# A change to a kernel

A Trainium2 kernel in Tile for eight cores. Each change is traced through the code before it is run; then its result is given, and at the end why.

## The inputs

From the reference program:

~~~python
D_MODEL = 1024
BATCH = 1
SEQ = 512
DEPTH = 2
GRID_W = 64
CTX_LEN = 256
N_MIXERS = 2
N_ATTN_LAYERS = (DEPTH + 1) // 2
N_SSM_LAYERS = DEPTH // 2
HEAD_DIM = 128
N_HEADS = D_MODEL // HEAD_DIM
N_KV_HEADS = 2
KV_REP = N_HEADS // N_KV_HEADS
Q_BLOCK = 128
ROPE_THETA = 10000.0
SSM_GROUP = 16
SSM_GROUPS = D_MODEL // SSM_GROUP
SSM_STATE = 64
STEP_MIN = 1e-3
STEP_MAX = 1e-1
D_FF = 2816
CONV_W = 3
N_MOD = 6
EPS = 1e-6
kernel_name = "hybrid_attn_s5_convffn_dit"
~~~

The reference program's inputs, by name, type and shape, before any split over the cores:

~~~text
x: bfloat16 [1, 512, 1024]
c: bfloat16 [1, 1024]
ctx: bfloat16 [1, 256, 1024]
c_ctx: bfloat16 [1024]
w_mod: bfloat16 [2, 1024, 6144]
b_mod: bfloat16 [2, 6144]
g_pre_mix: bfloat16 [2, 1024]
g_post_mix: bfloat16 [2, 1024]
g_pre_ffn: bfloat16 [2, 1024]
g_post_ffn: bfloat16 [2, 1024]
w_qkv: bfloat16 [1, 1024, 1536]
q_norm_g: bfloat16 [1, 128]
k_norm_g: bfloat16 [1, 128]
w_o: bfloat16 [1, 1024, 1024]
ssm_lambda_re: bfloat16 [1, 2, 64, 64]
ssm_lambda_im: bfloat16 [1, 2, 64, 64]
ssm_log_step: bfloat16 [1, 2, 64]
ssm_b_re: bfloat16 [1, 2, 64, 64, 16]
ssm_b_im: bfloat16 [1, 2, 64, 64, 16]
ssm_c_re: bfloat16 [1, 2, 64, 16, 64]
ssm_c_im: bfloat16 [1, 2, 64, 16, 64]
ssm_d: bfloat16 [1, 1024]
w_glu_a: bfloat16 [1, 1024, 1024]
w_glu_b: bfloat16 [1, 1024, 1024]
w_up: bfloat16 [2, 1024, 5632]
conv_w: bfloat16 [2, 3, 5632]
conv_b: bfloat16 [2, 5632]
w_down: bfloat16 [2, 2816, 1024]
~~~

## The kernel

This version passes the check below.

~~~python
import math
import numpy as np
import concourse.bass as bass
from concourse import mybir
F32 = mybir.dt.float32
F16 = mybir.dt.float16
BF = mybir.dt.bfloat16
I32 = mybir.dt.int32
ACT = mybir.ActivationFunctionType
ALU = mybir.AluOpType
AX = mybir.AxisListType
GROUPS = [list(range(8))]
CORES = ("core_a", "core_b", "hbm")
EPS = 1e-6
KT = 8
NCTX, NLAT = 32, 64
FW = (128, 128, 96)
CTX, LAT = 0, 1
NS = (NCTX, NLAT)
SPECIFIC = (ACT.Exp, ACT.Ln, ACT.Silu, ACT.Tanh, ACT.Sin)
def input_shard_spec():
    return {
        "c": (None, CORES),
        "c_ctx": (CORES,),
        "w_mod": (None, CORES, None),
        "w_down": (None, CORES, None),
        "ssm_lambda_re": (None, None, CORES, None),
        "ssm_lambda_im": (None, None, CORES, None),
        "ssm_log_step": (None, None, CORES),
        "ssm_b_re": (None, None, CORES, None, None),
        "ssm_b_im": (None, None, CORES, None, None),
        "ssm_c_re": (None, None, CORES, None, None),
        "ssm_c_im": (None, None, CORES, None, None),
        "ssm_d": (None, CORES),
    }
def _consts():
    f16 = np.float16
    ident = np.eye(128, dtype=f16)
    rot = np.zeros((128, 128), f16)
    for i in range(64):
        rot[i + 64, i] = -1
        rot[i, i + 64] = 1
    perm = np.zeros((128, 96), f16)
    for q in range(48):
        perm[q if q < 16 else 32 + q - 16, q] = 1
        perm[15 - q if q < 16 else 32 + 31 - (q - 16), 48 + q] = 1
    row = np.repeat(np.arange(8, dtype=np.float32), 64)
    col = np.tile(np.arange(64, dtype=np.float32), 8)
    freq = (np.float32(10000.0) ** (-np.arange(32, dtype=np.float32) / np.float32(32))).astype(np.float32)
    ang = np.concatenate([row[:, None] * freq, col[:, None] * freq], axis=-1).T
    cos = np.concatenate([np.cos(ang)] * 2, 0).astype(f16)
    sin = np.concatenate([np.sin(ang)] * 2, 0).astype(f16)
    c16 = np.concatenate([ident, rot, perm, cos, sin], axis=1)
    pf = np.concatenate([np.arange(18), 15 - np.arange(16), np.arange(48)])
    pb = np.concatenate([17 - np.arange(18), np.arange(16), np.arange(48)])
    c32 = np.concatenate([np.tile(pf[None], (64, 1)), np.tile(pb[None], (64, 1))]).astype(np.float32)
    return np.ascontiguousarray(c16), np.ascontiguousarray(c32)
class K:
    def __init__(self, tc, ins, out):
        self.tc, self.nc, self.ins, self.out = tc, tc.nc, ins, out
        self.phase = []
        self.pre = None
        self.uid = 0
        self.ut = {}
        self.L = None
    def nosync(self, inst, other):
        self.tc.add_manual_dep(
            inst.ins, other.ins.name,
            mybir.DependencyInfo(mybir.DependencyClass.NoSync, mybir.DependencyReason.DATA), reason="order")
    def sync(self, inst, other):
        self.tc.add_manual_dep(
            inst.ins, other.ins.name,
            mybir.DependencyInfo(mybir.DependencyClass.Sync, mybir.DependencyReason.DATA), reason="gate")
    def table(self, name):
        p = self.nc.scalar.preload_act_table_set(name)
        for i in self.phase:
            self.nosync(p, i)
        self.phase = []
        self.pre = p
    def act(self, out, in_, func, **kw):
        i = self.nc.scalar.activation(out, in_, func, **kw)
        if func in SPECIFIC:
            if self.pre is not None:
                self.nosync(i, self.pre)
            self.phase.append(i)
        return i
    def t(self, shape, dt, name, tag=None, pool=None, **kw):
        self.uid += 1
        pool = pool or self.sb
        return pool.tile(shape, dt, name=f"{name}_{self.uid}", tag=tag or f"{name}_{self.uid}", **kw)
    def rt(self, shape, dt, tag, pool=None):
        self.uid += 1
        return (pool or self.rot_pool).tile(shape, dt, name=f"{tag}_{self.uid}", tag=tag, bufs=2)
    def e2(self, shape, dt):
        self.uid += 1
        return self.E.tile(shape, dt, name=f"e2_{self.uid}", tag="e2", bufs=4)
    def ps(self):
        self.uid += 1
        return self.pp.tile([128, 512], F32, name=f"mm_{self.uid}", tag="mm", bufs=3)
    def ps2(self):
        self.uid += 1
        return self.pp.tile([128, 1024], F32, name=f"pair_{self.uid}", tag="pair", bufs=2)
    def psx(self):
        self.uid += 1
        return self.pp.tile([128, 512], F32, name=f"pre_{self.uid}", tag="pre", bufs=1)
    def fill(self, n):
        for _ in range(n):
            if next(self.gen, None) is None:
                break
    def coll(self, out, in_, kind, pat):
        with self.tc.collective(replica_groups=GROUPS, shared_outs=[out], sems=1) as cc:
            (r,) = cc.sems
            i = cc.remote_dma_broadcast_einops(out, in_, remote_sem=r, **{kind: pat})
            cc.wait_inc(r, i, acquire=[out])
    def allgather(self, out, in_):
        self.coll(out, in_, "repeat", "R p f -> S p R f")
    def alltoall(self, out, in_):
        self.coll(out, in_, "rearrange", "R p S f -> S p R f")
    def evac(self, i, out, in_):
        if i % 2 == 0:
            return self.nc.vector.tensor_copy(out, in_)
        return self.act(out, in_, ACT.Identity)
    def run(self):
        tc, nc = self.tc, self.nc
        with tc.sbuf_pool(name="sb", bufs=1) as self.sb, tc.sbuf_pool(name="rot", bufs=2) as self.rot_pool, \
                tc.psum_pool(name="pp", bufs=1) as self.pp:
          with tc.sbuf_pool(name="early", bufs=1) as self.E:
            self.setup()
            self.gen = self.ssm_gen()
            self.ssm_angles()
            self.mods()
            self.xnorm()
            self.qkv()
            self.attend()
            self.wo(CTX)
            self.wo(LAT)
          with tc.sbuf_pool(name="late", bufs=1, reuse_waits="tile") as self.L:
            self.mod_send(1, 0, 6, self.wm1)
            self.table("silu_and_others")
            self.ffn_up(0, CTX)
            self.ffn_up(0, LAT)
            self.mod_finish()
            self.table("natural_log_exp_and_others")
            self.ffn_down(0, CTX)
            self.ffn_down(0, LAT)
            self.fill(1000)
            for s in (CTX, LAT):
                self.ffn_end(0, s)
            self.table("silu_and_others")
            self.ssm()
            self.table("natural_log_exp_and_others")
            self.glu_end()
            self.table("silu_and_others")
            self.ffn_up(1, LAT)
            self.table("natural_log_exp_and_others")
            self.ffn_down(1, LAT)
            self.ffn_end(1, LAT)
    def load(self, out, in_, gate=None):
        d = self.nc.sync.dma_start(out=out, in_=in_)
        if gate is not None:
            self.sync(d, gate)
        return d
    def setup(self):
        nc, ins, t = self.nc, self.ins, self.t
        self.pid = pid = nc.sync.partition_id()
        n16, n32 = _consts()
        k16, k32 = nc.inline_tensor(n16, name="k16"), nc.inline_tensor(n32, name="k32")
        self.H = H = (slice(0, 64), slice(64, 128))
        self.lst = t([128, 8], BF, "lst")
        self.lam = t([128, 2, 8], BF, "lam")
        for d in range(2):
            self.load(self.lst[H[d], :], ins["ssm_log_step"][0][d:d + 1, :].to_broadcast([64, 8]))
        for i, nm in enumerate(("ssm_lambda_re", "ssm_lambda_im")):
            for d in range(2):
                self.load(self.lam[H[d], i, :], ins[nm][0][d].rearrange("g n -> n g"))
        self.c32 = t([128, n32.shape[1]], F32, "c32", pool=self.E)
        self.load(self.c32[:], k32[:])
        self.cvec = t([128, 2], BF, "cvec")
        self.load(self.cvec[:, 0:1], ins["c_ctx"].rearrange("(p f) -> p f", f=1))
        self.load(self.cvec[:, 1:2], ins["c"].rearrange("o (p f) -> p (o f)", f=1))
        wm0 = self.wm0 = t([128, 6144], BF, "wm0", tag="wm")
        self.load(wm0[:, 0:2048], ins["w_mod"][0][:, 0:2048])
        self.xt = []
        for i in range(6):
            x = t([128, 1024], BF, "xt", pool=self.E)
            src = ins["ctx"][0] if i < 2 else ins["x"][0]
            r = i if i < 2 else i - 2
            self.load(x[:], src[128 * r:128 * r + 128, :])
            self.xt.append(x)
            if i == 0:
                self.c16 = t([128, 352], F16, "c16")
                self.load(self.c16[:], k16[:, 0:352])
                vr1 = t([96, 128], BF, "vr1", pool=self.E)
                self.load(vr1[:], ins["b_mod"].rearrange("l (m p) -> (l m) p", p=128))
                vr2 = t([67, 128], BF, "vr2", pool=self.E)
                for j, nm in enumerate(("g_pre_mix", "g_post_mix", "g_pre_ffn", "g_post_ffn")):
                    self.load(vr2[16 * j:16 * j + 16, :], ins[nm].rearrange("l (k p) -> (l k) p", p=128))
                for j, nm in enumerate(("q_norm_g", "k_norm_g", "ssm_d")):
                    self.load(vr2[64 + j:65 + j, :], ins[nm][:, :])
        self.ident, self.rotm, self.perm = (self.c16[:, a:b] for a, b in ((0, 128), (128, 256), (256, 352)))
        self.rope = t([128, 1024], F16, "rope", pool=self.E)
        self.cos, self.sin = self.rope[:, 0:512], self.rope[:, 512:1024]
        self.k16 = k16
        self.ones = t([128, 128], BF, "ones")
        nc.vector.memset(self.ones[:], 1.0)
        self.eps = t([128, 2], F32, "eps")
        nc.vector.memset(self.eps[:, 0:1], EPS)
        nc.vector.memset(self.eps[:, 1:2], 4 * EPS)
        self.vr1, self.vr2 = vr1, vr2
    def columns(self):
        nc, t = self.nc, self.t
        self.bT = t([128, 2, 6, 8], F32, "bT")
        p = self.ps()
        nc.tensor.matmul(p[:, 0:96], lhsT=self.vr1[:], rhs=self.ident[0:96, 0:96], start=True, stop=True)
        nc.vector.tensor_copy(self.bT[:].rearrange("p l m k -> p (l m k)"), p[:, 0:96])
        self.gT = t([128, 67], F32, "gT")
        p = self.ps()
        nc.tensor.matmul(p[:, 0:67], lhsT=self.vr2[:], rhs=self.ident[0:67, 0:67], start=True, stop=True)
        nc.vector.tensor_copy(self.gT[:], p[:, 0:67])
        self.gq = t([128, 2], F32, "gq")
        nc.vector.tensor_scalar(self.gq[:, 0:1], self.gT[:, 64:65], 128 ** -0.5, None, ALU.mult)
        nc.vector.tensor_copy(self.gq[:, 1:2], self.gT[:, 65:66])
        self.gd = self.gT[:, 66:67]
    def g(self, kind, l):
        o = 16 * kind + 8 * l
        return self.gT[:, o:o + 8]
    def bulk(self, gate):
        nc, ins, t, pid, H = self.nc, self.ins, self.t, self.pid, self.H
        self.wqkv = t([128, KT, 3, 128], BF, "wqkv", tag="e6", pool=self.E)
        wq = ins["w_qkv"][0].rearrange("(k p) n -> p k n", p=128)
        kv = (pid // 4) * 128
        for i, o in ((1, kv + 1024), (0, pid * 128), (2, kv + 1280)):
            self.load(self.wqkv[:, :, i, :], wq[:, :, bass.ds(o, 128)], gate)
        self.load(self.rope[:], self.k16[:, 352:], gate)
        self.load(self.wm0[:, 2048:6144], ins["w_mod"][0][:, 2048:6144], gate)
        self.raw = t([128, 2, 8, 16], BF, "raw")
        self.crow = t([128, 2, 2, 64], BF, "crow")
        for i in range(2):
            for d in range(2):
                self.load(self.raw[H[d], i], ins[("ssm_b_re", "ssm_b_im")[i]][0][d].rearrange("g n c -> n g c"), gate)
                self.load(self.crow[:, i, d, :], ins[("ssm_c_re", "ssm_c_im")[i]][0][d].rearrange("g c n -> (g c) n"), gate)
        xo = t([96, 1024], BF, "xo", pool=self.E)
        self.xo = [xo[64:96, :], xo[0:64, :]]
        for s, nm in ((CTX, "ctx"), (LAT, "x")):
            self.load(self.xo[s], ins[nm][0][bass.ds(pid * NS[s], NS[s]), :], gate)
        self.wo_w = t([128, 8, 1024], BF, "wo", tag="w16")
        src = ins["w_o"][0].rearrange("(k p) n -> p k n", p=128)
        for h in range(2):
            self.load(self.wo_w[:, 4 * h:4 * h + 4], src[:, 4 * h:4 * h + 4], gate)
        self.vr3 = vr3 = t([48, 128], BF, "vr3", pool=self.E)
        nc.gpsimd.memset(vr3[:], 0.0)
        for h in range(2):
            for ft in range(3):
                o, b, w = pid * 352 + (2816 * h + 128 * ft), 24 * h + 8 * ft, FW[ft]
                self.load(vr3[b:b + 6, 0:w], ins["conv_w"].rearrange("l t f -> (l t) f")[:, bass.ds(o, w)], gate)
                self.load(vr3[b + 6:b + 8, 0:w], ins["conv_b"][:, bass.ds(o, w)], gate)
        self.wu, self.wd = [], []
        self.load_ffn(0, gate)
        self.wm1 = self.t([128, 6144], BF, "wm1", tag="wm")
        self.load(self.wm1[:], ins["w_mod"][1], gate)
    def load_ffn(self, l, gate):
        ins, t, pid = self.ins, self.t, self.pid
        wu = t([128, KT, 2, 352], BF, "wu", tag="wu")
        src = ins["w_up"][l].rearrange("(k p) n -> p k n", p=128)
        for h in (1, 0):
            self.load(wu[:, :, h, :], src[:, :, bass.ds(pid * 352 + 2816 * h, 352)], gate)
        wd = t([128, 3, 1024], BF, "wd", tag="wd")
        self.load(wd[:, 0:2, :], ins["w_down"][l][0:256, :].rearrange("(k p) n -> p k n", p=128), gate)
        self.load(wd[0:96, 2, :], ins["w_down"][l][256:352, :], gate)
        self.wu.append(wu)
        self.wd.append(wd)
    def conv_cols(self):
        nc = self.nc
        self.cv = self.t([128, 48], F32, "cv")
        p = self.psx()
        nc.tensor.matmul(p[:, 0:48], lhsT=self.vr3[:], rhs=self.ident[0:48, 0:48], start=True, stop=True)
        nc.vector.tensor_copy(self.cv[:], p[:, 0:48])
    def mods(self):
        nc, t = self.nc, self.t
        self.table("silu_and_others")
        silu = self.silu = t([128, 2], F16, "silu")
        self.act(silu[:], self.cvec[:], ACT.Silu)
        self.modT = t([128, 2, 2, 6, 8], F32, "modT")
        self.G, self.S, self.PM = {}, {}, {}
        self.bulk(self.mod_send(0, 0, 2, self.wm0))
    def mod_send(self, l, m0, m1, wm):
        nc, t = self.nc, self.t
        nm = m1 - m0
        p = self.psx()
        pv = p[:, 0:nm * 16].rearrange("p (c s) -> p c s", s=2)
        for c in range(nm * 8):
            o = (m0 * 8 + c) * 128
            nc.tensor.matmul(pv[:, c, :], lhsT=wm[:, o:o + 128], rhs=self.silu[:], start=True, stop=True)
        mine = t([128, 2, nm * 8], F32, "modp")
        cp = nc.vector.tensor_copy(mine[:], pv.rearrange("p c s -> p s c"))
        every = t([128, 8, 2 * nm * 8], F32, "mode", tag="mode")
        self.allgather(every[:], mine[:].rearrange("p s c -> p (s c)"))
        self.pend = (l, m0, m1, every)
        return cp
    def mod_finish(self):
        nc, t = self.nc, self.t
        l, m0, m1, every = self.pend
        nm = m1 - m0
        red = t([128, 2, nm, 8], F32, "modr")
        nc.vector.reduce_sum(red[:].rearrange("p s m k -> p (s m k)"), every[:].rearrange("p r f -> p f r"), axis=AX.X)
        for s in range(2):
            nc.vector.tensor_add(self.modT[:, l, s, m0:m1, :], red[:, s], self.bT[:, l, m0:m1, :])
        if m0 <= 1 < m1:
            self.pre_vec(l, 0)
        if m0 <= 4 < m1:
            self.pre_vec(l, 1)
        for i, m in ((0, 2), (1, 5)):
            if m0 <= m < m1:
                pm = self.PM[l, i] = t([128, 2, 8], F32, "PM")
                for s in range(2):
                    nc.vector.tensor_mul(pm[:, s], self.modT[:, l, s, m, :], self.g(1 + 2 * i, l))
    def pre_vec(self, l, i):
        nc = self.nc
        g = self.G[l, i] = self.t([128, 2, 8], F32, "G")
        for s in range(2):
            nc.vector.scalar_tensor_tensor(g[:, s], self.modT[:, l, s, 3 * i + 1, :], 1.0, self.g(2 * i, l), ALU.add, ALU.mult)
        self.S[l, i] = self.modT[:, l, :, 3 * i, :]
    def xnorm(self):
        nc, t = self.nc, self.t
        ss = t([128, 6], F32, "ss")
        for i in (0, 1, 2, 3, 4, 5):
            junk = self.e2([128, 1024], BF)
            if i in (0, 2):
                nc.vector.scalar_tensor_tensor(junk[:], self.xt[i][:], 1.0, self.xt[i][:], ALU.mult, ALU.mult, accum_out=ss[:, i:i + 1])
            else:
                self.act(junk[:], self.xt[i][:], ACT.Square, accum_out=ss[:, i:i + 1])
        self.ssm_sin()
        self.table("natural_log_exp_and_others")
        self.columns()
        rs = t([128, 6], F32, "rs")
        dg = t([128, 6, 128], F16, "dg", pool=self.E)
        for a, b in ((0, 2), (2, 6)):
            self.rsqrt(rs[:, a:b], ss[:, a:b], 1.0 / 1024)
            for i in range(a, b):
                nc.vector.tensor_scalar(dg[:, i, :], self.ident, rs[:, i:i + 1], None, ALU.mult)
        self.hT = [t([128, KT, 256], F16, "hTc", tag="ev0"), t([128, KT, 512], F16, "hTl", tag="ev1")]
        self.mod_finish()
        G, S = self.G[0, 0], self.S[0, 0]
        for s, tiles in ((CTX, (0, 1)), (LAT, (2, 3, 4, 5))):
            N = 128 * len(tiles)
            for k in range(KT):
                if k % 2 == 0:
                    p2 = self.ps2()
                p = p2[:, 512 * (k % 2):512 * (k % 2) + 512]
                for j, i in enumerate(tiles):
                    nc.tensor.matmul(p[:, 128 * j:128 * j + 128], lhsT=self.xt[i][:, 128 * k:128 * k + 128], rhs=dg[:, i, :], start=True, stop=True)
                o = self.hT[s][:, k, :]
                if k % 2:
                    self.act(o, p[:, 0:N], ACT.Identity, scale=G[:, s, k:k + 1], bias=S[:, s, k:k + 1])
                else:
                    nc.vector.tensor_scalar(o, p[:, 0:N], G[:, s, k:k + 1], S[:, s, k:k + 1], ALU.mult, ALU.add)
    def own_x(self):
        nc, t = self.nc, self.t
        self.x = []
        for s in range(2):
            n = NS[s]
            p = self.psx()
            for k in range(KT):
                nc.tensor.matmul(p[:, k * n:(k + 1) * n], lhsT=self.xo[s][:, 128 * k:128 * k + 128], rhs=self.ident[(64, 0)[s]:(64, 0)[s] + n, (64, 0)[s]:(64, 0)[s] + n], start=True, stop=True)
            x = t([128, KT * n], F32, "x0", tag="x%d" % s, bufs=2)
            nc.vector.tensor_copy(x[:], p[:, 0:KT * n])
            self.x.append(x)
    def rsqrt(self, out, in_, scale, eps=0):
        P = in_.shape[0]
        w = in_.shape[1]
        ln = self.e2([P, w], F32) if w >= 256 else self.rt([P, w], F32, "ln%d" % w)
        self.act(ln[:], in_, ACT.Ln, scale=scale, bias=self.eps[0:P, eps:eps + 1])
        return self.act(out, ln[:], ACT.Exp, scale=-0.5)
    def qkv(self):
        nc, t = self.nc, self.t
        self.qT, self.kT = [None, None], [None, None]
        self.v = t([128, 6, 128], BF, "v", pool=self.E)
        def proj(s, which, p):
            N = 8 * NS[s]
            for k in range(KT):
                nc.tensor.matmul(p[:, 0:N], lhsT=self.wqkv[:, k, which, :], rhs=self.hT[s][:, k, :], start=(k == 0), stop=(k == KT - 1))
        def values(tiles):
            p = self.ps()
            for j, i in enumerate(tiles):
                h, c = (self.hT[0], i) if i < 2 else (self.hT[1], i - 2)
                for k in range(KT):
                    nc.tensor.matmul(p[:, 128 * j:128 * j + 128], lhsT=h[:, k, 128 * c:128 * c + 128], rhs=self.wqkv[:, k, 2, :], start=(k == 0), stop=(k == KT - 1))
            self.act(self.v[:, tiles[0]:tiles[-1] + 1, :].rearrange("p a b -> p (a b)"), p[:, 0:128 * len(tiles)], ACT.Identity)
        def square(p):
            sq = self.rt([128, 512], BF, "sq", self.E)
            self.act(sq[:], p, ACT.Square)
            return sq
        def stat(sq):
            p2 = self.ps()
            nc.tensor.matmul(p2[:], lhsT=self.ones[:], rhs=sq[:], start=True, stop=True)
            rb = self.e2([128, 512], F32)
            self.rsqrt(rb[:], p2[:], 1.0 / 128)
            return rb
        def norm(p, which, rb, N):
            qn = t([128, N], F16, "qn", pool=self.E)
            nc.vector.scalar_tensor_tensor(qn[:], p, self.gq[:, which:which + 1], rb, ALU.mult, ALU.mult)
            return qn
        def rope(qn):
            p3 = self.ps()
            nc.tensor.matmul(p3[:], lhsT=self.rotm, rhs=qn[:], start=True, stop=True)
            a = self.rt([128, 512], F16, "ra", self.E)
            b = self.rt([128, 512], F16, "rbb", self.E)
            nc.vector.tensor_mul(a[:], qn[:], self.cos)
            nc.vector.tensor_mul(b[:], p3[:], self.sin)
            q = t([128, 512], F16, "qr", pool=self.E)
            nc.vector.tensor_add(q[:], a[:], b[:])
            return q
        pc, pl = self.ps2(), self.ps2()
        proj(CTX, 1, pc[:, 0:256])
        proj(CTX, 0, pc[:, 256:512])
        sc = square(pc[:, 0:512])
        proj(LAT, 1, pl[:, 0:512])
        sk = square(pl[:, 0:512])
        rc = stat(sc)
        proj(LAT, 0, pl[:, 512:1024])
        sq = square(pl[:, 512:1024])
        self.kT[CTX] = norm(pc[:, 0:256], 1, rc[:, 0:256], 256)
        self.qT[CTX] = norm(pc[:, 256:512], 0, rc[:, 256:512], 256)
        rk = stat(sk)
        kn = norm(pl[:, 0:512], 1, rk[:], 512)
        values((0, 1))
        rq = stat(sq)
        qn = norm(pl[:, 512:1024], 0, rq[:], 512)
        self.kT[LAT] = rope(kn)
        values((2, 3, 4, 5))
        self.qT[LAT] = rope(qn)
        self.mod_send(0, 2, 6, self.wm0)
        self.own_x()
    def attend(self):
        nc, t = self.nc, self.t
        send = [t([128, 8, n], BF, "os", pool=self.E) for n in NS]
        self.orecv = [t([128, 8, n], BF, "or") for n in NS]
        tiles = [(CTX, 0), (CTX, 1), (LAT, 0), (LAT, 1), (LAT, 2), (LAT, 3)]
        st = {}
        def scores(i):
            s, qt = tiles[i]
            q = self.qT[s][:, 128 * qt:128 * qt + 128]
            p = self.ps2()
            nc.tensor.matmul(p[:, 256:512], lhsT=q, rhs=self.kT[CTX][:], start=True, stop=True)
            e = 512
            if s == LAT:
                nc.tensor.matmul(p[:, 512:1024], lhsT=q, rhs=self.kT[LAT][:], start=True, stop=True)
                e = 1024
            m = self.rt([128, 3], F32, "mx", self.E)
            nc.vector.tensor_reduce(m[:, 0:1], p[:, 256:e], axis=AX.X, op=ALU.max, negate=True)
            pr = self.rt([128, 768], F16, "pr", self.E)
            self.act(pr[:, 0:e - 256], p[:, 256:e], ACT.Exp, bias=m[:, 0:1], accum_out=m[:, 1:2])
            st[i] = [pr, m, (e - 256) // 128]
        def turn(i):
            pr, m, nk = st[i]
            nc.vector.reciprocal(m[:, 2:3], m[:, 1:2])
            dg = self.rt([128, 128], F16, "dgp", self.E)
            nc.vector.tensor_scalar(dg[:], self.ident, m[:, 2:3], None, ALU.mult)
            pT = self.rt([128, 6, 128], F16, "pT", self.E)
            for a, b in ((0, 2), (2, 6)):
                if a >= nk:
                    break
                p = self.ps()
                for kt in range(a, b):
                    nc.tensor.matmul(p[:, 128 * (kt - a):128 * (kt - a) + 128], lhsT=pr[:, 128 * kt:128 * kt + 128], rhs=dg[:], start=True, stop=True)
                self.evac(0 if a == 0 else 1, pT[:, a:b, :].rearrange("p a b -> p (a b)"), p[:, 0:128 * (b - a)])
            st[i].append(pT)
        def mix(i):
            s, qt = tiles[i]
            n = NS[s]
            pT, nk = st[i][3], st[i][2]
            p = self.ps()
            for kt in range(nk):
                nc.tensor.matmul(p[:, 0:128], lhsT=self.v[:, kt, :], rhs=pT[:, kt, :], start=(kt == 0), stop=(kt == nk - 1))
            nd = 128 // n
            self.act(send[s][:, nd * qt:nd * qt + nd, :].rearrange("p a b -> p (a b)"), p[:, 0:128], ACT.Identity)
            if i in (1, 5):
                self.alltoall(self.orecv[s][:], send[s][:])
        for i in range(8):
            if i < 6:
                scores(i)
            if 1 <= i < 7:
                turn(i - 1)
            if i >= 2:
                mix(i - 2)
    def wo(self, s):
        nc = self.nc
        n = NS[s]
        p = self.ps()
        for m in range(8):
            for k in range(KT):
                nc.tensor.matmul(p[:, m * n:(m + 1) * n], lhsT=self.wo_w[:, k, 128 * m:128 * m + 128], rhs=self.orecv[s][:, k, :], start=(k == 0), stop=(k == KT - 1))
        if s == CTX:
            self.mod_finish()
            self.conv_cols()
            self.ev = [None, None]
        self.boundary(s, p[:, 0:8 * n], self.PM[0, 0], self.G[0, 1], self.S[0, 1], 0)
        self.gather_h(s)
    def stat(self, sq, n, eps=0):
        nc = self.nc
        p = self.ps()
        for k in range(KT):
            nc.tensor.matmul(p[:, 0:n], lhsT=self.ones[:], rhs=sq[:, k * n:(k + 1) * n], start=(k == 0), stop=(k == KT - 1))
        rb = self.rt([128, n], BF, "rstd%d" % n)
        self.rsqrt(rb[:], p[:, 0:n], 1.0 / 1024, eps)
        return rb
    def boundary(self, s, z, PM, G, S, eps):
        nc, t = self.nc, self.t
        n = NS[s]
        v3 = lambda a: a.rearrange("p (k n) -> p k n", n=n)
        bk = lambda a: a[:, s, :].unsqueeze(2).to_broadcast([128, KT, n])
        bt = lambda a: a.unsqueeze(1).to_broadcast([128, KT, n])
        sq = self.rt([128, KT * n], BF, "bsq%d" % n)
        self.act(sq[:], z, ACT.Square)
        rb = self.stat(sq, n, eps)
        zm = self.rt([128, KT * n], BF, "zm%d" % n)
        nc.vector.tensor_tensor(v3(zm[:]), v3(z), bk(PM), ALU.mult)
        nc.vector.tensor_tensor(v3(zm[:]), v3(zm[:]), bt(rb[:]), ALU.mult)
        xn = t([128, KT * n], F32, "xn", tag="x%d" % s, bufs=2)
        nc.vector.tensor_add(xn[:], self.x[s][:], zm[:])
        self.x[s] = xn
        if G is None:
            return
        sq2 = self.rt([128, KT * n], BF, "bsq%d" % n)
        self.act(sq2[:], xn[:], ACT.Square)
        rb2 = self.stat(sq2, n)
        xg = self.rt([128, KT * n], BF, "zm%d" % n)
        nc.vector.tensor_tensor(v3(xg[:]), v3(xn[:]), bk(G), ALU.mult)
        nc.vector.tensor_tensor(v3(xg[:]), v3(xg[:]), bt(rb2[:]), ALU.mult)
        self.h = t([128, KT, n], F16, "h", tag="h%d" % s, bufs=2)
        nc.vector.tensor_tensor(self.h[:], v3(xg[:]), bk(S), ALU.add)
    def gather_h(self, s):
        n = NS[s]
        ev = self.t([128, 8, KT * n], F16, "ev", tag="ev%d" % s)
        self.allgather(ev[:], self.h[:].rearrange("p k n -> p (k n)"))
        self.ev[s] = ev
    def ffn_up(self, l, s):
        nc, t = self.nc, self.t
        n = NS[s]
        N = 8 * n
        ev = self.ev[s][:].rearrange("p r (k n) -> p r k n", n=n)
        ut = self.ut[s] = t([128, 3, N], BF, "ut", tag="ut%d" % s)
        for ft in range(3):
            w = FW[ft]
            ys = []
            pair = self.ps2()
            for h in (1, 0):
                p = pair[:, 512 * h:512 * h + 512]
                for k in range(KT):
                    first = nc.tensor.matmul(p[0:w, 0:N].rearrange("p (r n) -> p r n", n=n), lhsT=self.wu[l][:, k, h, 128 * ft:128 * ft + w], rhs=ev[:, :, k, :], start=(k == 0), stop=(k == KT - 1))
                col = lambda tap: self.cv[0:w, 24 * h + 8 * ft + tap:24 * h + 8 * ft + tap + 1]
                y = self.rt([128, N], F32, "y%d" % h)
                self.act(y[0:w], p[0:w, 0:N], ACT.Identity, scale=col(3 * l + 1), bias=col(6 + l))
                nc.vector.scalar_tensor_tensor(y[0:w, 1:N], p[0:w, 0:N - 1], col(3 * l), y[0:w, 1:N], ALU.mult, ALU.add)
                nc.vector.scalar_tensor_tensor(y[0:w, 0:N - 1], p[0:w, 1:N], col(3 * l + 2), y[0:w, 0:N - 1], ALU.mult, ALU.add)
                ys.append(y)
            sl = self.rt([128, N], F32, "sl")
            self.act(sl[0:w], ys[0][0:w], ACT.Silu)
            nc.vector.tensor_mul(ut[0:w, ft, :], sl[0:w], ys[1][0:w])
            self.fill(1)
        if l == 0 and s == CTX:
            self.late_loads(first)
    def late_loads(self, gate):
        ins, t = self.ins, self.t
        self.wg = []
        for nm in ("w_glu_b", "w_glu_a"):
            w = t([128, 8, 1024], BF, "wg", **(dict(tag="w16") if nm == "w_glu_a" else dict(pool=self.L)))
            src = ins[nm][0].rearrange("(k p) n -> p k n", p=128)
            for h in range(2):
                self.load(w[:, 4 * h:4 * h + 4], src[:, 4 * h:4 * h + 4], gate)
            self.wg.insert(0, w)
    def ffn_down(self, l, s):
        nc, t = self.nc, self.t
        n = NS[s]
        N = 8 * n
        rec = []
        for half in range(2):
            send = t([128, 8, 4, n], BF, "ds", tag="ds", bufs=2, pool=self.L)
            recv = t([128, 8, 4 * n], BF, "dr", tag="dr%d" % s, bufs=2, pool=self.L)
            for mm in range(4):
                m = 4 * half + mm
                p = self.ps()
                for ft in range(3):
                    w = FW[ft]
                    nc.tensor.matmul(p[:, 0:N], lhsT=self.wd[l][0:w, ft, 128 * m:128 * m + 128], rhs=self.ut[s][0:w, ft, :], start=(ft == 0), stop=(ft == 2))
                self.evac(mm, send[:, :, mm, :], p[:, 0:N].rearrange("p (r n) -> p r n", n=n))
            self.alltoall(recv[:], send[:].rearrange("p r m n -> p r (m n)"))
            rec.append(recv)
        if l == 0 and s == CTX:
            self.rec = {}
        self.rec[s] = rec
    def ffn_end(self, l, s):
        nc, t = self.nc, self.t
        n = NS[s]
        p = self.ps()
        for half in range(2):
            for r in range(8):
                nc.tensor.matmul(p[:, half * 4 * n:(half + 1) * 4 * n], lhsT=self.ident, rhs=self.rec[s][half][:, r, :], start=(r == 0), stop=(r == 7))
        if l == 0:
            if s == CTX:
                self.u = []
            self.boundary(s, p[:, 0:8 * n], self.PM[0, 1], self.G[1, 0], self.S[1, 0], 0)
            u = t([128, 8, n], F16, "u", pool=self.L)
            self.alltoall(u[:], self.h[:])
            self.u.append(u)
            return
        self.boundary(s, p[:, 0:8 * n], self.PM[1, 1], None, None, 0)
        xb = self.rt([128, KT * n], BF, "bsq%d" % n)
        nc.vector.tensor_copy(xb[:], self.x[s][:])
        fin = self.rt([64, 1024], BF, "sl")
        for half in range(2):
            p = self.ps()
            for k in range(4):
                kk = 4 * half + k
                nc.tensor.matmul(p[0:64, 128 * k:128 * k + 128], lhsT=xb[:, kk * n:(kk + 1) * n], rhs=self.ident, start=True, stop=True)
            self.evac(half, fin[:, 512 * half:512 * half + 512], p[0:64, :])
        allx = t([64, 8, 1024], BF, "allx", tag="w16")
        self.allgather(allx[:], fin[:])
        nc.sync.dma_start(out=self.out[0].rearrange("(r t) d -> t r d", r=8), in_=allx[:])
    def ssm_angles(self):
        nc, t = self.nc, self.t
        V = nc.vector
        self.table("natural_log_exp_and_others")
        dt = t([128, 8], F32, "dt", pool=self.E)
        self.act(dt[:], self.lst[:], ACT.Exp)
        W = t([128, 3, 8], F32, "ssw", pool=self.E)
        V.tensor_mul(W[:, 0], self.lam[:, 0], dt[:])
        V.tensor_mul(W[:, 1], self.lam[:, 1], dt[:])
        self.reduce_angle(W[:, 1], W[:, 1], 8)
        V.tensor_scalar(W[:, 2], W[:, 1], 16.0, None, ALU.mult)
        self.reduce_angle(W[:, 2], W[:, 2], 8)
        b = lambda i, w: W[:, i].unsqueeze(2).to_broadcast([128, 8, w])
        c = lambda a, w: self.c32[:, a:a + w].unsqueeze(1).to_broadcast([128, 8, w])
        mag = self.mag = t([128, 8, 34], F32, "mag")
        V.tensor_tensor(mag[:], b(0, 34), c(0, 34), ALU.mult)
        self.act(mag[:], mag[:], ACT.Exp)
        ang = self.ang = t([128, 2, 8, 82], F32, "ang")
        V.tensor_tensor(ang[:, 0, :, 0:34], b(1, 34), c(0, 34), ALU.mult)
        V.tensor_tensor(ang[:, 0, :, 34:82], b(2, 48), c(34, 48), ALU.mult)
        V.tensor_scalar(ang[:, 1], ang[:, 0], math.pi / 2, None, ALU.add)
        f = ang[:].rearrange("p a b c -> p (a b c)")
        self.reduce_angle(f, f, f.shape[1])
    def ssm_sin(self):
        f = self.ang[:].rearrange("p a b c -> p (a b c)")
        self.act(f, f, ACT.Sin)
        self.S_rot, self.C_rot = self.ang[:, 0, :, 34:82], self.ang[:, 1, :, 34:82]
    def reduce_angle(self, out, in_, w):
        V = self.nc.vector
        k = self.t([128, w], F32, "rk", tag="e6", pool=self.E)
        kk = k[:]
        V.tensor_scalar(kk, in_, 1.0 / (2 * math.pi), 12582912.0, ALU.mult, ALU.add)
        V.tensor_scalar(kk, kk, 12582912.0, None, ALU.subtract)
        V.scalar_tensor_tensor(out, kk, -2 * math.pi, in_, ALU.mult, ALU.add)
        V.tensor_scalar(out, out, 3.1415925, -3.1415925, ALU.min, ALU.max)
    def ssm_gen(self):
        nc, t, H = self.nc, self.t, self.H
        V = nc.vector
        PW = t([128, 2, 8, 34], F32, "PW")
        pr, pi = PW[:, 0], PW[:, 1]
        V.tensor_mul(pr, self.mag[:], self.ang[:, 1, :, 0:34])
        V.tensor_mul(pi, self.mag[:], self.ang[:, 0, :, 0:34])
        yield 1
        D0 = self.D0 = t([128, 2, 2, 4, 48], F32, "D0")
        for d, i in ((0, 16), (1, 1)):
            for r in range(2):
                for b in range(2):
                    V.tensor_copy(D0[H[d], b, r], self.mag[H[d], 4 * b:4 * b + 4, i:i + 1].to_broadcast([64, 4, 48]))
        V.memset(D0[:].rearrange("p a b c d -> p (a b c) d")[:, :, 0:1], 0.0)
        yield 1
        f = t([128, 8, 8], F32, "ff")
        a_re, a_im, den, nr, fr, fi, t1, t2 = (f[:, i] for i in range(8))
        for d in range(2):
            V.tensor_copy(f[H[d], 0:2], PW[H[d], :, :, (1, 16)[d]])
        lre, lim = self.lam[:, 0], self.lam[:, 1]
        V.tensor_mul(t1, lre, lre)
        V.tensor_mul(t2, lim, lim)
        V.tensor_add(den, t1, t2)
        V.reciprocal(den, den)
        V.tensor_scalar(nr, a_re, -1.0, None, ALU.add)
        yield 1
        V.tensor_mul(t1, nr, lre)
        V.tensor_mul(t2, a_im, lim)
        V.tensor_add(fr, t1, t2)
        V.tensor_mul(fr, fr, den)
        V.tensor_mul(t1, a_im, lre)
        V.tensor_mul(t2, nr, lim)
        V.tensor_sub(fi, t1, t2)
        V.tensor_mul(fi, fi, den)
        yield 1
        raw = self.raw
        bx = self.rt([128, 2, 2, 8, 16], F32, "y0")
        BX = t([128, 2, 2, 8, 16], F16, "BX")
        for i, ff in enumerate((fr, fi)):
            for r in range(2):
                V.tensor_tensor(bx[:, i, r], raw[:, r], ff.unsqueeze(2).to_broadcast([128, 8, 16]), ALU.mult)
        V.tensor_sub(BX[:, 0, 0], bx[:, 0, 0], bx[:, 1, 1])
        V.tensor_add(BX[:, 0, 1], bx[:, 0, 1], bx[:, 1, 0])
        nc.gpsimd.tensor_copy(BX[:, 1, 1], BX[:, 0, 0])
        nc.gpsimd.tensor_scalar(BX[:, 1, 0], BX[:, 0, 1], -1.0, None, ALU.mult)
        CX = t([128, 2, 2, 8, 16], F16, "CX")
        p = self.psx()
        for r in range(2):
            nc.tensor.matmul(p[:, 128 * r:128 * r + 128], lhsT=self.crow[:, r].rearrange("p a b -> p (a b)"), rhs=self.ident, start=True, stop=True)
        for (i, r), q, sg in (((0, 0), 0, 1.0), ((0, 1), 1, -1.0), ((1, 0), 1, -1.0), ((1, 1), 0, -1.0)):
            self.act(CX[:, i, r].rearrange("p a b -> p (a b)"), p[:, 128 * q:128 * q + 128], ACT.Identity, scale=sg)
        yield 1
        Wc = self.Wc = t([128, 2, 8, 18, 16], F16, "Wc")
        WT = self.WT = t([128, 2, 8, 2, 128], F16, "WT")
        for b in range(4):
            gs = slice(2 * b, 2 * b + 2)
            pe = t([128, 2, 2, 34, 16], F16, "pe", tag="pe")
            for i in range(2):
                nc.gpsimd.tensor_copy(pe[:, i], PW[:, i, gs, :].unsqueeze(3).to_broadcast([128, 2, 34, 16]))
            yield 1
            for r in range(2):
                q1 = self.rt([128, 2, 18, 16], F16, "q1")
                q2 = self.rt([128, 2, 18, 16], F16, "q2")
                xb = lambda a: a[:, gs, :].unsqueeze(2).to_broadcast([128, 2, 18, 16])
                V.tensor_tensor(q1[:], xb(CX[:, 0, r]), pe[:, 0, :, 0:18, :], ALU.mult)
                yield 1
                V.tensor_tensor(q2[:], xb(CX[:, 1, r]), pe[:, 1, :, 0:18, :], ALU.mult)
                yield 1
                V.tensor_tensor(Wc[:, r, gs], q1[:], q2[:], ALU.add)
                yield 1
            for r in range(2):
                q1 = self.rt([128, 2, 18, 16], F16, "q1")
                q2 = self.rt([128, 2, 18, 16], F16, "q2")
                xb = lambda a: a[:, gs, :].unsqueeze(2).to_broadcast([128, 2, 16, 16])
                V.tensor_tensor(q1[:, :, 0:16], xb(BX[:, 0, r]), pe[:, 0, :, 18:34, :], ALU.mult)
                yield 1
                V.tensor_tensor(q2[:, :, 0:16], xb(BX[:, 1, r]), pe[:, 1, :, 18:34, :], ALU.mult)
                yield 1
                p = self.psx()
                for g in range(2):
                    for h in range(2):
                        for q, (st, sp) in ((q1, (True, False)), (q2, (False, True))):
                            nc.tensor.matmul(p[:, 128 * (2 * g + h):128 * (2 * g + h) + 128], lhsT=q[:, g, 8 * h:8 * h + 8, :].rearrange("p a b -> p (a b)"), rhs=self.ident, start=st, stop=sp)
                self.act(WT[:, r, gs].rearrange("p a b c -> p (a b c)"), p[:], ACT.Identity)
                yield 1
        while self.L is None:
            yield 1
        BZ = t([128, 2, 2, 8, 16], F16, "BZ", pool=self.L)
        nc.gpsimd.memset(BZ[:], 0.0)
        for d in range(2):
            nc.gpsimd.tensor_copy(BZ[H[d], d], BX[H[d], 0])
        Kall = t([16, 8, 496], F16, "Kall", pool=self.L)
        for g in range(8):
            p = self.psx()
            for lo, hi, terms in ((0, 240, ((1, 32),)), (240, 256, ((1, 272), (0, 0))), (256, 496, ((0, 16),))):
                mm = [(d, o, r) for d, o in terms for r in range(2)]
                for i, (d, o, r) in enumerate(mm):
                    nc.tensor.matmul(p[0:16, lo:hi], lhsT=BZ[:, d, r, g, :], rhs=Wc[:, r, g].rearrange("p a b -> p (a b)")[:, o:o + hi - lo], start=(i == 0), stop=(i == len(mm) - 1))
            self.act(Kall[:, g, :], p[0:16, 0:496], ACT.Identity)
            yield 1
        M = self.M = t([128, 2, 8, 256], F16, "M", pool=self.L)
        for j in range(16):
            self.load(M[(j % 8) * 16:(j % 8) * 16 + 16, j // 8], Kall[:, :, (15 - j) * 16:(15 - j) * 16 + 256])
    def ssm(self):
        nc, t, H = self.nc, self.t, self.H
        V = nc.vector
        uc, ul = (u[:].rearrange("p a b -> p (a b)") for u in self.u)
        U = t([64, 8, 16, 16], F16, "U", tag="dr1", bufs=2, pool=self.L)
        nc.gpsimd.memset(U[:], 0.0)
        e = 0
        for u, q in ((uc, slice(0, 16)), (ul, slice(32, 64))):
            u3 = u.rearrange("p (q j) -> p q j", j=16)
            for jb in range(4):
                p = self.ps()
                for jj in range(4):
                    last = nc.tensor.matmul(p[q, 128 * jj:128 * jj + 128], lhsT=u3[:, :, 4 * jb + jj], rhs=self.ident, start=True, stop=True)
                self.evac(e, U[q, :, 4 * jb:4 * jb + 4, :].rearrange("p g j c -> p j g c"), p[q].rearrange("p (j g c) -> p j g c", g=8, c=16))
                e += 1
        self.load_ffn(1, last)
        ub = t([128, 8, 2, 96], F16, "ub", tag="dr1", bufs=2, pool=self.L)
        for gb in range(4):
            p = self.ps()
            for gg in range(2):
                for h in range(2):
                    i = 2 * gg + h
                    nc.tensor.matmul(p[:, 96 * i:96 * i + 96], lhsT=U[:, 2 * gb + gg, 8 * h:8 * h + 8, :].rearrange("p a b -> p (a b)"), rhs=self.perm[0:64, :], start=True, stop=True)
            self.evac(gb, ub[:, 2 * gb:2 * gb + 2].rearrange("p a b c -> p (a b c)"), p[:, 0:384])
        Y = t([32, 16, 8, 16], BF, "Y", tag="ds", bufs=2, pool=self.L)
        St = t([128, 2, 8, 32], F16, "St", pool=self.L)
        for b in range(2):
            gs = slice(4 * b, 4 * b + 4)
            p = self.ps2()
            for g in range(4):
                for r in range(2):
                    for d in range(2):
                        for h in range(2):
                            o = 512 * r + 48 * g
                            nc.tensor.matmul(p[H[d], o:o + 48], lhsT=self.WT[:, r, 4 * b + g, h, 64 * d:64 * d + 64], rhs=ub[:, 4 * b + g, h, 48 * d:48 * d + 48], start=(h == 0), stop=(h == 1))
            v = p[:].rearrange("p (r x) -> p r x", r=2)[:, :, 0:192].rearrange("p r (g q) -> p r g q", q=48)
            rot = lambda a, lo, hi: a[:, gs, lo:hi]
            ga, gb_, gg_ = (self.rt([128, 2, 4, 48], F32, tg) for tg in ("y0", "y1", "sl"))
            for r in range(2):
                V.tensor_tensor(ga[:, r], v[:, r], rot(self.C_rot, 0, 48), ALU.mult)
                V.tensor_tensor(gb_[:, r], v[:, r], rot(self.S_rot, 0, 48), ALU.mult)
            V.tensor_add(gg_[:, 0], ga[:, 0], gb_[:, 1])
            V.tensor_sub(gg_[:, 1], ga[:, 1], gb_[:, 0])
            hs = self.rt([128, 2, 4, 48], F32, "hs", self.L)
            fl = lambda x: x.rearrange("p a b c -> p (a b c)")
            V.tensor_tensor_scan(fl(hs[:]), fl(self.D0[:, b]), fl(gg_[:]), 0.0, ALU.mult, ALU.add)
            ha, hb = (self.rt([128, 2, 4, 32], F32, "h%d" % i, self.L) for i in range(2))
            for r in range(2):
                V.tensor_tensor(ha[:, r], hs[:, r, :, 15:47], rot(self.C_rot, 15, 47), ALU.mult)
                nc.gpsimd.tensor_tensor(hb[:, r], hs[:, r, :, 15:47], rot(self.S_rot, 15, 47), ALU.mult)
            for d in range(2):
                o = lambda r: St[H[d], r, gs, :] if d == 0 else St[H[d], r, gs, ::-1]
                V.tensor_tensor(o(0), ha[H[d], 0], hb[H[d], 1], ALU.subtract)
                V.tensor_tensor(o(1), ha[H[d], 1], hb[H[d], 0], ALU.add)
        for gb in range(4):
            p = self.ps()
            for gg in range(2):
                g = 2 * gb + gg
                o = p[0:32, 256 * gg:256 * gg + 256]
                for h in range(2):
                    nc.tensor.matmul(o, lhsT=ub[:, g, h, 16:48], rhs=self.M[:, h, g, :], start=(h == 0), stop=False)
                for r in range(2):
                    nc.tensor.matmul(o, lhsT=St[:, r, g, :], rhs=self.Wc[:, r, g, 1:17, :].rearrange("p a b -> p (a b)"), start=False, stop=(r == 1))
            self.evac(gb, Y[:, :, 2 * gb:2 * gb + 2, :].rearrange("p j g c -> p g j c"), p[0:32, :].rearrange("p (g j c) -> p g j c", g=2, c=16))
        py = self.ps()
        for j in range(16):
            nc.tensor.matmul(py[:, 32 * j:32 * j + 32], lhsT=Y[:, j].rearrange("p g c -> p (g c)"), rhs=self.ident[0:32, 0:32], start=True, stop=True)
        yt = self.rt([128, 512], F32, "y0")
        V.scalar_tensor_tensor(yt[:].rearrange("p (q j) -> p q j", j=16), ul.rearrange("p (q j) -> p q j", j=16), self.gd, py[:].rearrange("p (j q) -> p q j", q=32), ALU.mult, ALU.add)
        y2 = self.rt([128, 512], F32, "y1")
        self.act(y2[:], yt[:], ACT.Square)
        V.tensor_scalar(y2[:], y2[:], 0.044715 * math.sqrt(2 / math.pi), math.sqrt(2 / math.pi), ALU.mult, ALU.add)
        V.tensor_mul(y2[:], y2[:], yt[:])
        self.act(y2[:], y2[:], ACT.Tanh)
        V.tensor_scalar(y2[:], y2[:], 0.5, 0.5, ALU.mult, ALU.add)
        gs = self.rt([128, 8, 64], BF, "bsq64")
        V.tensor_mul(gs[:].rearrange("p a b -> p (a b)"), y2[:], yt[:])
        gr = self.rt([128, 8, 64], BF, "zm64")
        self.alltoall(gr[:], gs[:])
        pa, pb = self.ps(), self.ps()
        for p, w in ((pb, self.wg[1]), (pa, self.wg[0])):
            for m in range(8):
                for k in range(KT):
                    nc.tensor.matmul(p[:, 64 * m:64 * m + 64], lhsT=w[:, k, 128 * m:128 * m + 128], rhs=gr[:, k, :], start=(k == 0), stop=(k == KT - 1))
        th = self.rt([128, 512], F32, "sl")
        self.act(th[:], pb[:], ACT.Tanh, scale=0.5)
        self.z2 = self.rt([128, 512], F32, "y1")
        V.scalar_tensor_tensor(self.z2[:], th[:], 1.0, pa[:], ALU.add, ALU.mult)
    def glu_end(self):
        self.boundary(LAT, self.z2[:], self.PM[1, 0], self.G[1, 1], self.S[1, 1], 1)
        self.gather_h(LAT)
def kernel(tc, ins, outs):
    K(tc, ins, outs[0]).run()
~~~

## The check

Each version is built for the chip and then run in the instruction-level simulator with its race detector on. The run must end, and the outputs must be finite and agree with the reference within bounds. A version can fail by a data race, a semaphore race, a deadlock, NaN or inf, wrong values, a read of memory that it has not written, or a refusal by the build. The simulator fills memory that was never written with NaN and refuses most reads of bytes that still belong to an earlier tile. Tile gives a tile its slot at its first write; tiles of one tag take their slots in the order in which the code first writes them, while other ready work may be reordered; a deadlock over slots is found when the kernel is built. The race detector takes semaphore waits and drains, with what follows from them, as order. Queue order serves between TensorE's matmuls and transposes, except in the row-tile case below; on another engine it does not order a compute instruction's write after an earlier compute instruction's read, whatever the distance. It also counts as data races, when nothing orders them, two engines on one PSUM bank and 32-partition quadrant, reads included; two matmuls from different row tiles of one tiling mode into one bank and quadrant; and two Pool instructions in which different Q7 cores both read or both write the same 16 partitions, the cores being counted from each operand's start partition. A wait on an engine's compute instruction covers its earlier compute instructions. Most reads of SBUF or PSUM bytes last written under another tensor's name are refused, padding included.

## Change 1, to the kernel above

~~~diff
--- before.py
+++ after.py
@@ -127,15 +127,17 @@
           with tc.sbuf_pool(name="early", bufs=1) as self.E:
             self.setup()
             self.gen = self.ssm_gen()
-            self.ssm_angles()
             self.mods()
             self.xnorm()
+            self.ssm_angles()
             self.qkv()
+            self.fill(100)
             self.attend()
             self.wo(CTX)
             self.wo(LAT)
           with tc.sbuf_pool(name="late", bufs=1, reuse_waits="tile") as self.L:
             self.mod_send(1, 0, 6, self.wm1)
+            self.toeplitz()
             self.table("silu_and_others")
             self.ffn_up(0, CTX)
             self.ffn_up(0, LAT)
@@ -143,7 +145,6 @@
             self.table("natural_log_exp_and_others")
             self.ffn_down(0, CTX)
             self.ffn_down(0, LAT)
-            self.fill(1000)
             for s in (CTX, LAT):
                 self.ffn_end(0, s)
             self.table("silu_and_others")
@@ -166,15 +167,6 @@
         n16, n32 = _consts()
         k16, k32 = nc.inline_tensor(n16, name="k16"), nc.inline_tensor(n32, name="k32")
         self.H = H = (slice(0, 64), slice(64, 128))
-        self.lst = t([128, 8], BF, "lst")
-        self.lam = t([128, 2, 8], BF, "lam")
-        for d in range(2):
-            self.load(self.lst[H[d], :], ins["ssm_log_step"][0][d:d + 1, :].to_broadcast([64, 8]))
-        for i, nm in enumerate(("ssm_lambda_re", "ssm_lambda_im")):
-            for d in range(2):
-                self.load(self.lam[H[d], i, :], ins[nm][0][d].rearrange("g n -> n g"))
-        self.c32 = t([128, n32.shape[1]], F32, "c32", pool=self.E)
-        self.load(self.c32[:], k32[:])
         self.cvec = t([128, 2], BF, "cvec")
         self.load(self.cvec[:, 0:1], ins["c_ctx"].rearrange("(p f) -> p f", f=1))
         self.load(self.cvec[:, 1:2], ins["c"].rearrange("o (p f) -> p (o f)", f=1))
@@ -197,6 +189,15 @@
                     self.load(vr2[16 * j:16 * j + 16, :], ins[nm].rearrange("l (k p) -> (l k) p", p=128))
                 for j, nm in enumerate(("q_norm_g", "k_norm_g", "ssm_d")):
                     self.load(vr2[64 + j:65 + j, :], ins[nm][:, :])
+        self.lst = t([128, 8], BF, "lst")
+        self.lam = t([128, 2, 8], BF, "lam")
+        for d in range(2):
+            self.load(self.lst[H[d], :], ins["ssm_log_step"][0][d:d + 1, :].to_broadcast([64, 8]))
+        for i, nm in enumerate(("ssm_lambda_re", "ssm_lambda_im")):
+            for d in range(2):
+                self.load(self.lam[H[d], i, :], ins[nm][0][d].rearrange("g n -> n g"))
+        self.c32 = t([128, n32.shape[1]], F32, "c32", pool=self.E)
+        self.load(self.c32[:], k32[:])
         self.ident, self.rotm, self.perm = (self.c16[:, a:b] for a, b in ((0, 128), (128, 256), (256, 352)))
         self.rope = t([128, 1024], F16, "rope", pool=self.E)
         self.cos, self.sin = self.rope[:, 0:512], self.rope[:, 512:1024]
@@ -329,7 +330,6 @@
                 nc.vector.scalar_tensor_tensor(junk[:], self.xt[i][:], 1.0, self.xt[i][:], ALU.mult, ALU.mult, accum_out=ss[:, i:i + 1])
             else:
                 self.act(junk[:], self.xt[i][:], ACT.Square, accum_out=ss[:, i:i + 1])
-        self.ssm_sin()
         self.table("natural_log_exp_and_others")
         self.columns()
         rs = t([128, 6], F32, "rs")
@@ -344,9 +344,7 @@
         for s, tiles in ((CTX, (0, 1)), (LAT, (2, 3, 4, 5))):
             N = 128 * len(tiles)
             for k in range(KT):
-                if k % 2 == 0:
-                    p2 = self.ps2()
-                p = p2[:, 512 * (k % 2):512 * (k % 2) + 512]
+                p = (self.ps() if k % 2 else self.ps2())[:, 0:512]
                 for j, i in enumerate(tiles):
                     nc.tensor.matmul(p[:, 128 * j:128 * j + 128], lhsT=self.xt[i][:, 128 * k:128 * k + 128], rhs=dg[:, i, :], start=True, stop=True)
                 o = self.hT[s][:, k, :]
@@ -557,7 +555,6 @@
             sl = self.rt([128, N], F32, "sl")
             self.act(sl[0:w], ys[0][0:w], ACT.Silu)
             nc.vector.tensor_mul(ut[0:w, ft, :], sl[0:w], ys[1][0:w])
-            self.fill(1)
         if l == 0 and s == CTX:
             self.late_loads(first)
     def late_loads(self, gate):
@@ -620,7 +617,6 @@
     def ssm_angles(self):
         nc, t = self.nc, self.t
         V = nc.vector
-        self.table("natural_log_exp_and_others")
         dt = t([128, 8], F32, "dt", pool=self.E)
         self.act(dt[:], self.lst[:], ACT.Exp)
         W = t([128, 3, 8], F32, "ssw", pool=self.E)
@@ -640,9 +636,9 @@
         V.tensor_scalar(ang[:, 1], ang[:, 0], math.pi / 2, None, ALU.add)
         f = ang[:].rearrange("p a b c -> p (a b c)")
         self.reduce_angle(f, f, f.shape[1])
-    def ssm_sin(self):
-        f = self.ang[:].rearrange("p a b c -> p (a b c)")
+        self.table("silu_and_others")
         self.act(f, f, ACT.Sin)
+        self.table("natural_log_exp_and_others")
         self.S_rot, self.C_rot = self.ang[:, 0, :, 34:82], self.ang[:, 1, :, 34:82]
     def reduce_angle(self, out, in_, w):
         V = self.nc.vector
@@ -708,7 +704,7 @@
         WT = self.WT = t([128, 2, 8, 2, 128], F16, "WT")
         for b in range(4):
             gs = slice(2 * b, 2 * b + 2)
-            pe = t([128, 2, 2, 34, 16], F16, "pe", tag="pe")
+            pe = self.rt([128, 2, 2, 34, 16], F16, "pe")
             for i in range(2):
                 nc.gpsimd.tensor_copy(pe[:, i], PW[:, i, gs, :].unsqueeze(3).to_broadcast([128, 2, 34, 16]))
             yield 1
@@ -737,13 +733,11 @@
                             nc.tensor.matmul(p[:, 128 * (2 * g + h):128 * (2 * g + h) + 128], lhsT=q[:, g, 8 * h:8 * h + 8, :].rearrange("p a b -> p (a b)"), rhs=self.ident, start=st, stop=sp)
                 self.act(WT[:, r, gs].rearrange("p a b c -> p (a b c)"), p[:], ACT.Identity)
                 yield 1
-        while self.L is None:
-            yield 1
-        BZ = t([128, 2, 2, 8, 16], F16, "BZ", pool=self.L)
+        BZ = t([128, 2, 2, 8, 16], F16, "BZ")
         nc.gpsimd.memset(BZ[:], 0.0)
         for d in range(2):
             nc.gpsimd.tensor_copy(BZ[H[d], d], BX[H[d], 0])
-        Kall = t([16, 8, 496], F16, "Kall", pool=self.L)
+        Kall = self.Kall = t([16, 8, 496], F16, "Kall")
         for g in range(8):
             p = self.psx()
             for lo, hi, terms in ((0, 240, ((1, 32),)), (240, 256, ((1, 272), (0, 0))), (256, 496, ((0, 16),))):
@@ -752,15 +746,16 @@
                     nc.tensor.matmul(p[0:16, lo:hi], lhsT=BZ[:, d, r, g, :], rhs=Wc[:, r, g].rearrange("p a b -> p (a b)")[:, o:o + hi - lo], start=(i == 0), stop=(i == len(mm) - 1))
             self.act(Kall[:, g, :], p[0:16, 0:496], ACT.Identity)
             yield 1
-        M = self.M = t([128, 2, 8, 256], F16, "M", pool=self.L)
+    def toeplitz(self):
+        M = self.M = self.t([128, 2, 8, 256], F16, "M", pool=self.L)
         for j in range(16):
-            self.load(M[(j % 8) * 16:(j % 8) * 16 + 16, j // 8], Kall[:, :, (15 - j) * 16:(15 - j) * 16 + 256])
+            self.load(M[(j % 8) * 16:(j % 8) * 16 + 16, j // 8], self.Kall[:, :, (15 - j) * 16:(15 - j) * 16 + 256])
     def ssm(self):
         nc, t, H = self.nc, self.t, self.H
         V = nc.vector
         uc, ul = (u[:].rearrange("p a b -> p (a b)") for u in self.u)
         U = t([64, 8, 16, 16], F16, "U", tag="dr1", bufs=2, pool=self.L)
-        nc.gpsimd.memset(U[:], 0.0)
+        V.memset(U[:], 0.0)
         e = 0
         for u, q in ((uc, slice(0, 16)), (ul, slice(32, 64))):
             u3 = u.rearrange("p (q j) -> p q j", j=16)
~~~

### Trace

1. Diff, hunk by hunk.
 - `run`: `ssm_angles` moves after `mods` and `xnorm`; `fill(100)` follows `qkv`; `toeplitz` follows `mod_send(1, 0, 6, ...)`; `fill(1000)` goes.
 - `setup`: the loads of `lst`, `lam` and `c32` move after the `xt` loop.
 - `xnorm`: `ssm_sin` goes. Odd k takes `ps()` (tag `mm`, 3 slots), even k takes `ps2()` (tag `pair`, 2 slots).
 - `ffn_up`: `fill(1)` goes.
 - `ssm_angles`: loses its opening table load and gains `silu_and_others`, Sin, `natural_log_exp_and_others`.
 - `ssm_gen`: `pe` moves to the `rot` pool with 2 slots; `BZ` and `Kall` move from `late` to `sb`.
 - `toeplitz`: `M` and its 16 loads become a method.
 - `ssm`: the memset of `U` moves from Pool to Vector.

2. `fill(100)`: does the generator finish? It yields 5 times up to `CX`, then 13 for each of 4 values of `b` (1 + 6 + 6), so 52, then 8 for `Kall`: 65. One hundred calls exhaust it, so `self.Kall`, `self.Wc` and `self.WT` exist before `toeplitz`. `raw`, `crow`, `mag`, `ang` and `ident` all have writers earlier in the code. Closed.

3. Space. The new early bytes are 4352 (second `pe`) + 1024 (`BZ`) + 7936 (`Kall`).
 - `sb`: `wm` 12288, `w16` 16384, `wu` 11264, `wd` 6144, `ev0`/`ev1` 12288, x tags 6144, h tags 3072, `ut` 4608, `or` 1536, `ang` 5248, `mag` 1088, `PW` 2176, `D0` 3072, `BX`/`CX` 2048, `Wc` 9216, `WT` 8192, `mode` 3072, `BZ` + `Kall` 8960, and about 6000 in small tiles: about 122800.
 - `rot`: `y0`/`y1`/`sl` 12288, `bsq` and `zm` 6144, `q1`/`q2` 4608, `pe` 8704, `rstd` and `ln` about 1300: about 33040.
 - `early`: `xt` 12288, `e6` 6144, `e2` 8192, `rope` 2048, `xo` 2048, `ra`/`rbb` 4096, `qn` 3072, `qr` 2048, `pr` 3072, `pT` 3072, `sq` 2048, `dg` 1536, `v` 1536, `os` 1536 and about 1700 more: about 54440.
 - The total is near 210300. The Trainium skill's SBUF page leaves about 208 KiB, 212992 bytes. `late` sums to 54784 without `BZ` and `Kall`, so its peak is near 210600. Both fit narrowly; no refusal follows from these numbers.

4. Table sets. Does Sin run under the right set? `self.table("silu_and_others")` is ordered after every earlier Exp and Ln in `phase`; Sin is ordered after that preload; the following `natural_log_exp_and_others` preload is ordered after Sin. The earlier version also ran Sin under `silu_and_others`. The values are right, but this creates a chain: every Ln and Exp in `qkv` now follows Sin on ScalarE.

5. `xnorm` PSUM. Even k writes `ps2()[:, 0:512]` and odd k `ps()[:, 0:512]`; each is evacuated by one reader that needs no table. For LAT k = 0, 1 and 7 the widths stay 512. The banks are 3 + 4 + 1 = 8. Closed.

6. Slots of tag `e6`, pool `early`, default `bufs=1`. `bulk` has `self.wqkv = t([128, KT, 3, 128], BF, "wqkv", tag="e6", pool=self.E)`, first written by its three loads. `reduce_angle` has `k = self.t([128, w], F32, "rk", tag="e6", pool=self.E)`. The old order of first writes was rk, rk, rk, `wqkv`. The new order is `wqkv` (within `mods`), then rk (w = 8), rk (w = 8), rk (w = 1312). The first rk therefore needs `wqkv` released, after its last reader. The last reader is `values((2, 3, 4, 5))` in `qkv`, later in the code.

7. Can `qkv` finish with `wqkv` while rk waits, as the scheduler may reorder? The projections write `pc` and `pl`, the two `pair` slots, and need no Ln; they can run, as can the three `square` calls, because Square is not in `SPECIFIC`. The `mm` tiles come next in code order:
 - `stat(sc)`, read by Ln.
 - `stat(sk)`, read by Ln.
 - `values((0, 1))`, read by an Identity, so it can release.
 - `stat(sq)`, read by Ln, taking the released slot.
 - the `rope(kn)` tile.
 - `values((2, 3, 4, 5))`.
 After the first four, all three slots hold stat tiles waiting for Ln.

8. What does that Ln wait for? `self.act(ln[:], in_, ACT.Ln, ...)` gets `self.nosync(i, self.pre)`; `pre` is the preload after Sin. Sin reads `ang`, which the last `reduce_angle` writes, and `ang` also needs `W[:, 1]` from the first one. The first one writes `kk` in rk, which needs slot `e6`. Separately, `rope(kn)` needs `kn`, hence `rb`, hence the same Ln, and its tile is first written before that of `values((2, 3, 4, 5))`.

9. Closed loop: rk waits for `wqkv` release; the release waits for `values((2, 3, 4, 5))`; that waits for an `mm` slot behind `rope(kn)` and the stats; those wait for Ln; Ln waits for the preload, Sin, `ang`, and rk. No edge depends on timing. `early` has one `e6` slot and no printed line gives it a second.

10. Remaining places. The `psx` order is `mod_send`, `own_x`, generator tiles, `conv_cols`, `mod_send`; each tile's reader follows without needing a later `pre` tile. `V.memset(U[:], 0.0)` is a legal Vector write to SBUF, and Tile orders the evacuations after it. `toeplitz` reads rows 0 to 15 of `Kall`, columns at most 240 + 256 = 496, all written by the eight evacuations. `lst`, `lam` and `c32` are loaded in `setup` before use.

11. Weighing: space is narrow but fits; values and PSUM show no fault. The reversed order on tag `e6`, joined to the Sin and Ln table chain, is a certain cycle over slots, found when the kernel is built, before any run. The forecast is a deadlock.

Verdict before the run: it deadlocks (chance of passing: 4 in 100).

### Result

The version deadlocked.

~~~text
concourse.bass_interp.DeadlockException: Deadlock detected!
Tile rk_70_359 (needed by I-360, InstTensorScalarPtr from kernel.py::647) is waiting for a slot of tag 'e6' of pool 'early' (bufs=1); all of that tag's slots are held by wqkv_23_182.
If the tiles on a line above must be live at the same time, raise bufs= for their tag or give some of them another tag.
Core 0, ins I-361, InstTensorScalarPtr from kernel.py::648 deadlocked waiting for instruction I-360, InstTensorScalarPtr from kernel.py::647 to complete in instruction I-361
Core 0, ins I-362, InstTensorScalarPtr from kernel.py::649 deadlocked waiting for instruction I-361, InstTensorScalarPtr from kernel.py::648 to complete in instruction I-362
Core 0, ins I-362, InstTensorScalarPtr from kernel.py::649 deadlocked waiting for instruction I-360, InstTensorScalarPtr from kernel.py::647 to complete in instruction I-362
Core 0, ins I-363, InstTensorScalarPtr from kernel.py::650 deadlocked waiting for instruction I-362, InstTensorScalarPtr from kernel.py::649 to complete in instruction I-363
Core 0, ins I-364, InstTensorScalarPtr from kernel.py::626 deadlocked waiting for instruction I-363, InstTensorScalarPtr from kernel.py::650 to complete in instruction I-364
Core 0, ins I-366, InstTensorScalarPtr from kernel.py::647 deadlocked waiting for instruction I-364, InstTensorScalarPtr from kernel.py::626 to complete in instruction I-366
Core 0, ins I-366, InstTensorScalarPtr from kernel.py::647 deadlocked waiting for instruction I-360, InstTensorScalarPtr from kernel.py::647 to start in instruction I-366
Core 0, ins I-367, InstTensorScalarPtr from kernel.py::648 deadlocked waiting for instruction I-366, InstTensorScalarPtr from kernel.py::647 to complete in instruction I-367
Core 0, ins I-368, InstTensorScalarPtr f
~~~

## Trying a fix

Steps 6 to 9 found this: `rk_70_359` is the first rk, written by I-360 (line 647), and `wqkv_23_182` holds the only `e6` slot. The scratch needs another tag without 5248 extra bytes; `e2`, in pieces of at most 512 columns, supplies it.

~~~diff
--- before.py
+++ after.py
@@ -643,5 +643,9 @@
     def reduce_angle(self, out, in_, w):
         V = self.nc.vector
-        k = self.t([128, w], F32, "rk", tag="e6", pool=self.E)
+        if w > 512:
+            for a in range(0, w, 328):
+                self.reduce_angle(out[:, a:a + 328], in_[:, a:a + 328], 328)
+            return
+        k = self.e2([128, w], F32)
         kk = k[:]
         V.tensor_scalar(kk, in_, 1.0 / (2 * math.pi), 12582912.0, ALU.mult, ALU.add)
~~~

The rk tiles now follow only the `junk` tiles of `xnorm` in `e2`, and each is released by Vector work alone, so Sin, Ln and `values` can proceed. 1312 is 4 times 328, and a 1312-byte piece fits the 2048-byte slots, so space stays near 210600 bytes of about 208 KiB. The pieces are disjoint and elementwise. The narrow space and a race hidden behind the deadlock, in the generator now run before `attend`, remain the risks. Chance of passing: 82 in 100.

The patched version passed the check.

The run confirms that `e2` takes the pieces without a ring over slots, and that space and values hold; the patched version was not run on a chip. The patch cures the fault for the check. It keeps every move of the change and gives up only the whole-width scratch in `e6`: the rk tiles now take turns with `junk`, `rb` and the wide `ln` tiles.

## Why change 1 failed

Tile gives a tile its slot at its first write, tiles of one tag come in code order, and a slot frees only after the last use of the tile that holds it. This is Tile's rule, applied when the kernel is built. In the kernel before the change, `ssm_angles` ran before `mods`, so the rk tiles came first on `e6` and Vector work alone released them before `wqkv` was written.

On a chip. The build stops while the instructions are being ordered, so no program exists and nothing reaches a chip.

The trace in hindsight. The forecast was right. Step 6 decided it, by listing the first writes on `e6` in the new order, and steps 7 to 9 hold. The recount agrees: 5 + 52 + 8 = 65 yields, rk widths 8, 8 and 1312, a space peak near 210600 bytes against about 208 KiB. One list is incomplete: step 10's `psx` order names one `mod_send` before `own_x`, but the code has two, in `mods` and in `qkv`; its conclusion stands. Step 4 is wrong that the change creates the chain from Sin to Ln and Exp: before the change, `self.ssm_sin()` already stood before the `natural_log_exp_and_others` preload in `xnorm`, so every Ln and Exp in `qkv` followed Sin there too. New is only that Sin waits for rk tiles that wait for `wqkv`. The message confirms the `e6` pair directly; the part through Ln and `mm` rests on the code. The trace named no second fault, and the patched version, which keeps the rest of the change, passed, in line with its closures on space, values and PSUM.

To carry over. When a change moves a producer across other code, list the first writes, in the new order, of every tag that has more tiles than slots. Then check whether the last use of a tile that holds a slot waits, by any path, such as other tags or table-load order, for the tile that needs the slot.
